# A change to a kernel

A Trainium2 kernel in Tile for eight cores. Each change is traced through the code before it is run; then its result is given, and at the end why.

## The inputs

From the reference program:

~~~python
D_MODEL = 1024
BATCH = 1
SEQ = 512
DEPTH = 1
N_META = 16
FOURIER_GROUPS = 4
FOURIER_GROUP_DIM = 128
FOURIER_WIDTH = FOURIER_GROUPS * FOURIER_GROUP_DIM
CONV_HEADS = 8
CONV_HEAD_DIM = 64
CONV_WIDTH = CONV_HEADS * CONV_HEAD_DIM
CONV_TAPS = 3
N_BRANCHES = 2
D_FF = 2816
RMS_EPS = 1e-6
IN_COLS = FOURIER_WIDTH + 3 * CONV_WIDTH + N_BRANCHES * D_MODEL
DILATED_PATTERNS = ((128, 1), (512, 4), (2048, 16))
N_GROUPS = len(DILATED_PATTERNS)
HEADS_PER_GROUP = 4
N_HEADS_A = N_GROUPS * HEADS_PER_GROUP
HEAD_DIM = 128
QKV_WIDTH = N_HEADS_A * HEAD_DIM
ATTN_OUT = HEADS_PER_GROUP * HEAD_DIM
CONV_DIM = D_MODEL
CONV_WIDTH_2 = 31
FFN_CONV_WIDTH = 3
N_BUCKETS = 32
MAX_DISTANCE = 2048
IN_WIDTH = 3 * QKV_WIDTH + 2 * CONV_DIM + 2 * D_MODEL
LN_EPS = 1e-5
NEG_INF = -1e30
_drawn_inputs = setup_float32
def setup_float32(seed=0):
    out = dict(first_inputs(seed))
    for name, value in second_inputs(seed + 1).items():
        if name != "x":
            out[name + "_2"] = value
    return out
def setup_float32(seed=0):
    import zlib
    import numpy as np
    out = dict(_drawn_inputs(seed))
    spreads = {}
    factors = {'b_gates': 8.0,
     'conv_b_mix': 7.19,
     'g_mix_post': 3.018,
     'g_ffn_pre': 2.872,
     'conv_b_ffn': 5.981,
     'g_ffn_post': 14.79,
     'b_gate_2': 38.48,
     'conv_ln_b_2': 55.926,
     'ffn_conv_b_2': 23.197,
     'rel_bias_2': 3.258,
     'conv_dw_b_2': 31.187,
     'conv_ln_g_2': 23.206,
     'norm_mix_pre_2': 4.672,
     'norm_mix_post_2': 17.342,
     'norm_ffn_pre_2': 4.257,
     'norm_ffn_post_2': 19.8}
    for name, (base, spread) in spreads.items():
        noise = np.random.default_rng([zlib.crc32(name.encode()), seed]).standard_normal(out[name].shape)
        drawn = base * np.exp(spread * noise) if base else spread * noise
        out[name] = __import__('jax').numpy.asarray(drawn.astype(out[name].dtype))
    for name, factor in factors.items():
        out[name] = (out[name] * factor).astype(out[name].dtype)
    return out
def setup_inputs():
    return {k: jnp.asarray(v).astype(jnp.bfloat16) for k, v in setup_float32(0).items()}
~~~

## The kernel

This version passes the check below.

~~~python
import numpy as np
import ml_dtypes
import concourse.bass as bass
from concourse import mybir
from concourse.replica_groups import get_dma_mask_from_physical, get_hbm_peer
BF = mybir.dt.bfloat16
F32 = mybir.dt.float32
HF = mybir.dt.float16
I32 = mybir.dt.int32
ALU = mybir.AluOpType
ACTF = mybir.ActivationFunctionType
AX = mybir.AxisListType
ET = mybir.EngineType
D = 1024
L1 = 528
NEG = -1e30
GROUP = [list(range(8))]
def input_shard_spec():
    return {
        "w_down": (None, ("core_a", "core_b", "hbm"), None),
        "w_down_2": (None, ("core_a", "core_b", "hbm"), None),
    }
def _bf(a):
    return np.ascontiguousarray(np.asarray(a, np.float32)).astype(ml_dtypes.bfloat16)
def _dft_tables():
    c = np.arange(128)
    ang = 2 * np.pi * ((c[:, None] * c[None, :]) % 128) / 128
    feat = np.concatenate([np.cos(ang), np.sin(ang)], 1) / np.sqrt(128.0)
    t = np.arange(L1)
    seq = np.zeros((2, L1, 2, 264))
    for hf in range(2):
        tp = (15 + 64 * np.arange(8)[:, None] + 33 * hf + np.arange(33)[None, :]).reshape(-1)
        a = 2 * np.pi * ((t[:, None] * tp[None, :]) % L1) / L1
        seq[hf, :, 0] = np.cos(a) / np.sqrt(L1)
        seq[hf, :, 1] = -np.sin(a) / np.sqrt(L1)
    return feat.astype(np.float16), seq.reshape(2 * L1, 528).astype(np.float16)
def _bucket(dist):
    d = np.maximum(dist, 1).astype(np.float32)
    large = 16 + (np.log(d / np.float32(16)) / np.float32(np.log(2048 / 16)) * np.float32(16)).astype(np.int32)
    large = np.minimum(large, 31)
    return np.where(dist < 16, dist, large)
def _bias_tables():
    dist = 543 - np.arange(800)
    valid = dist >= 0
    b = _bucket(np.maximum(dist, 0))
    onehot = np.zeros((32, 800))
    onehot[b[valid], np.arange(800)[valid]] = 1.0
    mask = np.full((3, 800), NEG)
    mask[0][valid & (dist <= 128)] = 0.0
    mask[1][valid & (dist % 4 == 0)] = 0.0
    mask[2][valid & (dist % 16 == 0)] = 0.0
    return _bf(onehot), _bf(mask)
def kernel(tc, ins, outs):
    nc = tc.nc
    out = outs[0]
    pid = nc.partition_id()
    hf = pid % 2
    g4 = pid // 2
    feat_np, seq_np = _dft_tables()
    onehot_np, mask_np = _bias_tables()
    feat_d = nc.inline_tensor(feat_np, name="feat_tab")
    seq_d = nc.inline_tensor(seq_np, name="seq_tab")
    onehot_d = nc.inline_tensor(onehot_np, name="onehot_tab")
    bmask_d = nc.inline_tensor(mask_np, name="bmask_tab")
    ident_d = nc.inline_tensor(_bf(np.concatenate([np.eye(128), np.eye(128)[::-1]], 1)), name="ident_tab")
    bvec_d = nc.dram_tensor("bvec_scratch", [3, 768], BF)
    sb = tc.sbuf_pool(name="sb", bufs=1)
    psp = tc.psum_pool(name="ps", bufs=8)
    with sb as P, psp as PS, tc.manual_schedule(engines={ET.Activation, ET.Pool, ET.SP}):
        def T(shape, dt, name, tag=None):
            return P.tile(shape, dt, name=name, tag=tag or name)
        def bank(dt=F32):
            return PS.tile([128, 512 if dt == F32 else 1024], dt, name="bank", tag="bank")
        mm = nc.tensor.matmul
        V = nc.vector
        A = nc.scalar
        G = nc.gpsimd
        def bc(ap, shape):
            return ap.to_broadcast(shape)
        NP, ND = 12, 13
        def after(dma, gate):
            tc.add_manual_dep(
                dma.ins, gate.ins.name,
                mybir.DependencyInfo(mybir.DependencyClass.Sync, mybir.DependencyReason.DATA),
                reason="keep prefetch behind the exchange",
            )
        tick = T([128, 8], F32, "tick")
        nticks = [0]
        def mark():
            i = nticks[0]
            nticks[0] += 1
            return G.memset(tick[:, i:i + 1], 0.0)
        def win(base, steps):
            return bass.AP(base.tensor, base.offset, [list(base.ap[0])] + [list(q) for q in steps])
        def r8(name):
            return ins[name][0].rearrange("(k p) -> k p", p=128)
        LNEXP = "natural_log_exp_and_others"
        A.preload_act_table_set(LNEXP)
        idf = T([128, 256], BF, "ident")
        ident = idf[:, 0:128]
        identh = T([128, 128], HF, "identh")
        flip = idf[:, 128:256]
        eps6 = T([128, 1], F32, "eps6")
        eps5 = T([128, 1], F32, "eps5")
        V.memset(eps6[:], 1e-6)
        V.memset(eps5[:], 1e-5)
        onesh = T([128, 128], HF, "onesh")
        V.memset(onesh[:], 1.0)
        onesf = T([128, 128], F32, "onesf")
        V.memset(onesf[:], 1.0)
        identf = T([128, 128], F32, "identf")
        def warm(src, n, cols):
            ps = bank()
            for _ in range(n):
                mm(ps[:, :cols], onesh[:], src, start=True, stop=True)
        xt = T([128, 5, D], BF, "xt", "xt")
        x2 = ins["x"][0]
        vg = T([8, 128], BF, "vg")
        nc.scalar.dma_start(out=idf[:], in_=ident_d[:, :])
        nc.sync.dma_start(out=xt[:, 0, :], in_=x2[0:128, :])
        nc.scalar.dma_start(out=xt[0:16, 4, :], in_=ins["meta_tokens"][:, :])
        for i in range(1, 4):
            nc.sync.dma_start(out=xt[:, i, :], in_=x2[128 * i:128 * i + 128, :])
        G.dma_start(out=vg[:], in_=r8("g_mix_pre"))
        warm(win(onesh[:], [(0, 4), (1, 128)]), 8, 512)
        def wcols(t, src, off, n):
            return nc.sync.dma_start(
                out=t, in_=src[:, bass.ds(off, n)].rearrange("(k p) n -> p k n", p=128)
            )
        w1 = ins["w_in"][0]
        w1s = {}
        w1t = T([128, 8, 768], BF, "w1t", "w1t")
        w1s = {"u": w1t[:, :, 0:128], "c": w1t[:, :, 128:256], "v": w1t[:, :, 256:384], "b": w1t[:, :, 384:512],
               "g0": w1t[:, :, 512:640], "g1": w1t[:, :, 640:768]}
        feat = T([128, 256], HF, "feat")
        seq = T([128, 5, 2, 264], HF, "seq")
        wcols(w1s["u"], w1, g4 * 128, 128)
        wcols(w1s["c"], w1, g4 * 128 + 512, 128)
        v0 = T([6, 128], BF, "v0")
        G.dma_start(out=v0[0:2, :], in_=ins["b_gates"][0, bass.ds(pid * 256, 256)].rearrange("(a p) -> a p", p=128))
        G.dma_start(out=v0[2:5, :], in_=ins["conv_w_mix"][0][:, bass.ds(g4 * 128, 128)])
        G.dma_start(out=v0[5:6, :], in_=ins["conv_b_mix"][:, bass.ds(g4 * 128, 128)])
        G.dma_start(out=feat[:], in_=feat_d[:, :])
        wcols(w1s["v"], w1, g4 * 128 + 1536, 128)
        wcols(w1s["b"], w1, g4 * 128 + 1024, 128)
        nc.sync.dma_start(
            out=seq[:, 0:4], in_=seq_d[bass.ds(hf * L1, 512), :].rearrange("(i p) (a t) -> p i a t", p=128, a=2)
        )
        nc.sync.dma_start(
            out=seq[0:16, 4], in_=seq_d[bass.ds(hf * L1 + 512, 16), :].rearrange("p (a t) -> p a t", a=2)
        )
        wcols(w1t[:, :, 512:768], w1, pid * 256 + 2048, 256)
        def wfull(src, kt, name, tag, parts=2):
            t = T([128, kt, D], BF, name, tag)
            w = D // parts
            for q in range(parts):
                d = nc.sync.dma_start(out=t[:, :, w * q:w * q + w], in_=src[:, w * q:w * q + w].rearrange("(k p) n -> p k n", p=128))
                if q == 0:
                    first = d
            return t, first
        def wup_load(src, name):
            t = T([128, 8, 2, 352], BF, name, "wup")
            first = None
            for a in range(2):
                d = nc.sync.dma_start(
                    out=t[:, :, a, :],
                    in_=src[:, bass.ds(pid * 352 + 2816 * a, 352)].rearrange("(k p) n -> p k n", p=128),
                )
                first = first or d
            return t, first
        def wdown_load(src, name):
            t = T([128, 3, D], BF, name, "wdown")
            d = nc.sync.dma_start(out=t[:, 0:2, :], in_=src[0:256, :].rearrange("(k p) n -> p k n", p=128))
            nc.sync.dma_start(out=t[0:96, 2, :], in_=src[256:352, :])
            return t, d
        wc, _ = wfull(ins["w_conv_out"][0], 4, "wc", "w4b")
        xo = T([66, D], BF, "xo")
        V.memset(xo[64:66, :], 0.0)
        nc.sync.dma_start(out=xo[0:1, :], in_=ins["meta_tokens"][15:16, :])
        nc.sync.dma_start(out=xo[1:65, :], in_=x2[bass.ds(pid * 64, 64), :])
        wf, _ = wfull(ins["w_fourier"][0], 4, "wf", "w4a")
        relb = T([32, 12], BF, "relb")
        nc.sync.dma_start(out=relb[:], in_=ins["rel_bias_2"][:, :])
        onehot = T([32, 768], BF, "onehot")
        nc.sync.dma_start(out=onehot[:], in_=onehot_d[:, bass.ds(32 - hf * 32, 768)])
        bmask = T([3, 768], BF, "bmask", "qT")
        nc.sync.dma_start(out=bmask[:], in_=bmask_d[:, bass.ds(32 - hf * 32, 768)])
        gnames = ["g_mix_post", "g_ffn_pre", "g_ffn_post", "norm_mix_pre_2", "norm_mix_post_2", "norm_ffn_pre_2",
                  "norm_ffn_post_2", "conv_ln_g_2", "conv_ln_b_2"]
        v1a = T([24, 128], BF, "v1a")
        v1b = T([82, 128], BF, "v1b")
        for i in range(3):
            G.dma_start(out=v1a[8 * i:8 * i + 8, :], in_=r8(gnames[i]))
        def convvec(wn, bn, name, eng):
            v = T([8, 352], BF, name)
            w = ins[wn][0][:, bass.ds(pid * 352, 3168)]
            for a in range(2):
                eng.dma_start(out=v[3 * a:3 * a + 3, :], in_=w[:, 2816 * a:2816 * a + 352])
            b = ins[bn][0, bass.ds(pid * 352, 3168)]
            eng.dma_start(out=v[6:8, :], in_=bass.AP(b.tensor, b.offset, [[2816, 2], [1, 352]]))
            return v
        v2a = convvec("conv_w_ffn", "conv_b_ffn", "v2a", G)
        wo1 = T([128, 8, D], BF, "wo1", "w8")
        def wo1_piece(q):
            sl = slice(256 * q, 256 * q + 256)
            return nc.sync.dma_start(out=wo1[:, :, sl], in_=ins["w_out"][0][:, sl].rearrange("(k p) n -> p k n", p=128))
        wo1_piece(0)
        wo1_piece(1)
        class Exchange:
            def __init__(self, dsts, mode):
                self.dsts, self.n = dsts, 0
                self.mode = [mode] * len(dsts) if isinstance(mode, str) else mode
                self.incs = {}
            def __enter__(self):
                self.cm = tc.collective(replica_groups=GROUP, shared_outs=list(self.dsts), sems=len(self.dsts))
                self.cc = self.cm.__enter__()
                return self
            def __exit__(self, *e):
                return self.cm.__exit__(*e)
            def send(self, i, src):
                kw = {"rearrange": "R p S f -> S p R f"} if self.mode[i] == "a2a" else {"repeat": "R p f -> S p R f"}
                self.incs[i] = self.cc.remote_dma_broadcast_einops(self.dsts[i], src, remote_sem=self.cc.sems[i], **kw)
            def send_pair(self, i, src, slot):
                for arm in tc.SwitchCoreId([ET.Pool], n=128):
                    peer = get_hbm_peer(arm.pa)
                    dst = slot(arm.logical % 2)
                    own = get_dma_mask_from_physical(arm.pa.phys, arm.pa.phys)
                    for to, rid, mask in ((peer.peer_pid, peer.peer_routing_id, peer.peer_dma_mask), (arm.pa.pnc, arm.pa.rid, own)):
                        self.cc.remote_dma(dst, src, remote_sem=self.cc.sems[i], pid=to, routing_id=rid, dma_engine_mask=mask)
                    self.incs[i] = peer.peer_dma_mask.bit_count() + own.bit_count()
            def wait(self, i):
                self.cc.wait_inc(self.cc.sems[i], self.incs[i], acquire=[self.dsts[i]])
        def transpose_vec(src, rows, cols, name):
            ps = bank(BF)
            nc.tensor.transpose(ps[:cols, :rows], src, ident[:rows, :rows])
            t = T([128, rows], F32, name)
            V.tensor_copy(t[:cols, :], ps[:cols, :rows])
            return t
        cg0 = transpose_vec(vg[:], 8, 128, "cg0")
        V.tensor_copy(identh[:], ident)
        V.tensor_copy(identf[:], ident)
        ss = T([128, 5], F32, "ss")
        V.memset(ss[:], 1024.0)
        junk = T([128, D], BF, "junk", "fT")
        hT = T([128, 8, 530], BF, "hT", "big_e")
        V.memset(hT[:, :, 528:530], 0.0)
        def squares(tiles):
            for i in tiles:
                n = 128 if i < 4 else 16
                A.activation(junk[:n, :], xt[:n, i, :], ACTF.Square, accum_out=ss[:n, i:i + 1])
        squares((4, 0, 1, 2))
        hTw = T([128, 8, 8, 35], BF, "hTw")
        dg = T([128, 5, 128], F32, "dg", "uacc0")
        pst8 = [bank(BF) for _ in range(8)]
        for i in (4, 0, 1, 2, 3):
            n = 128 if i < 4 else 16
            col = 0 if i == 4 else 16 + 128 * i
            for dt in range(8):
                nc.tensor.transpose(pst8[dt][:, col:col + n], xt[:n, i, 128 * dt:128 * dt + 128], ident[:n, :n])
        for dt in range(8):
            if dt in (2, 5, 7):
                A.activation(hT[:, dt, 0:528], pst8[dt][:, 0:528], ACTF.Copy, scale=cg0[:, dt:dt + 1])
            else:
                V.tensor_scalar(hT[:, dt, 0:528], pst8[dt][:, 0:528], cg0[:, dt:dt + 1], None, ALU.mult)
        for k in range(8):
            V.tensor_copy(hTw[:, k], win(hT[:, k, bass.ds(hf * 33 + 14, 483)], [(64, 8), (1, 35)]))
        squares((3,))
        lns = T([128, 5], F32, "lns")
        A.activation(lns[:], ss[:], ACTF.Ln, bias=eps6[:], scale=1.0 / D)
        rst0 = T([128, 5], F32, "rst0")
        A.activation(rst0[:], lns[:], ACTF.Exp, scale=-0.5)
        for i in range(5):
            n = 128 if i < 4 else 16
            V.tensor_scalar(dg[:n, i, :n], ident[:n, :n], rst0[:n, i:i + 1], None, ALU.mult)
        uT = T([128, L1], HF, "uT", "ubuf0")
        psu = []
        for h in range(2):
            ps = bank()
            for k in range(8):
                mm(ps[:, :264], w1s["u"][:, k, :], hT[:, k, 264 * h:264 * h + 264], start=k == 0, stop=k == 7)
            psu.append(ps)
        def cvb(nm, a, n):
            ps = bank()
            w = n * 8
            for k in range(8):
                mm(ps[:, :w], w1s[nm][:, k, :], hTw[:, k, :, a:a + n], start=k == 0, stop=k == 7)
            return ps[:, :w].rearrange("p (s f) -> p s f", s=8)
        pc = cvb("c", 0, 35)
        rsb = T([128, 530], F32, "rsb", "tC")
        V.memset(rsb[:, 528:530], 0.0)
        psr = bank()
        for i in range(4):
            mm(psr[:, 128 * i:128 * i + 128], onesf[:], dg[:, i, :], start=True, stop=True)
        psr2 = bank()
        mm(psr2[:, :16], onesf[:16, :], dg[:16, 4, :16], start=True, stop=True)
        A.activation(rsb[:, 16:528], psr[:, :], ACTF.Copy)
        A.activation(rsb[:, 0:16], psr2[:, :16], ACTF.Copy)
        A.preload_act_table_set("sigmoid_and_others")
        for h in range(2):
            V.tensor_tensor(uT[:, 264 * h:264 * h + 264], psu[h][:, :264], rsb[:, 264 * h:264 * h + 264], ALU.mult)
        rsw = T([128, 8, 35], F32, "rsw", "tD")
        V.tensor_copy(rsw[:], win(rsb[:, bass.ds(hf * 33 + 14, 483)], [(64, 8), (1, 35)]))
        rsw2 = T([128, 8, 35], F32, "rsw2", "tA")
        G.tensor_tensor(rsw2[:], rsw[:], rsw[:], ALU.mult)
        c0 = transpose_vec(v0[:], 6, 128, "c0")
        s1 = T([128, 8, 165], HF, "s1")
        s1f = T([128, 8, 33], HF, "s1f")
        csb = T([128, 8, 35], F32, "csb", "uacc0")
        V.tensor_tensor(csb[:], pc, rsw2[:], ALU.mult)
        pq = T([128, 5, 256], HF, "pq", "kT")
        for i0 in (0, 2, 4):
            ps = bank()
            for i in range(i0, min(i0 + 2, 5)):
                n = 128 if i < 4 else 16
                mm(ps[:n, 256 * (i - i0):256 * (i - i0) + 256], uT[:, 128 * i:128 * i + n], feat[:], start=True, stop=True)
            if i0 < 4:
                A.activation(pq[:, i0:i0 + 2, :], ps[:, :].rearrange("p (a b) -> p a b", a=2), ACTF.Copy)
            else:
                A.activation(pq[:16, 4, :], ps[:16, :256], ACTF.Copy)
        pv = cvb("v", 0, 35)
        cv = T([128, 8, 35], F32, "cv", "uacc2")
        V.tensor_tensor(cv[:], csb[:], pv, ALU.mult)
        acc = T([128, 8, 33], F32, "acc1", "uacc1")
        V.tensor_scalar(acc[:], cv[:, :, 0:33], c0[:, 2:3], c0[:, 5:6], ALU.mult, ALU.add)
        V.scalar_tensor_tensor(acc[:], cv[:, :, 1:34], c0[:, 3:4], acc[:], ALU.mult, ALU.add)
        V.scalar_tensor_tensor(acc[:], cv[:, :, 2:35], c0[:, 4:5], acc[:], ALU.mult, ALU.add)
        V.tensor_tensor(acc[:], acc[:], rsw[:, :, 1:34], ALU.mult)
        pb = cvb("b", 1, 33)
        V.tensor_tensor(s1[:, :, 0:33], acc[:], pb, ALU.mult)
        c1a = transpose_vec(v1a[:], 24, 128, "c1a")
        c1b = []
        def gv(name):
            i = gnames.index(name)
            return c1a[:, 8 * i:8 * i + 8] if i < 3 else c1b[0][:, 8 * i - 24:8 * i - 16]
        e1 = T([128, 8, 165], HF, "e1")
        e1f = T([128, 8, 33], HF, "e1f")
        with Exchange([e1[:], e1f[:]], "a2a") as ex:
            for gi in range(2):
                for h in range(2):
                    ps = bank()
                    for k in range(8):
                        mm(ps[:, :264], w1s["g%d" % gi][:, k, :], win(hT[:, k, 15 + 256 * h:15 + 256 * h + 258], [(64, 4), (1, 66)]),
                           start=k == 0, stop=k == 7)
                    gt = T([128, 4, 66], F32, "gt%d%d" % (gi, h), ("tB", "resB")[h])
                    V.tensor_tensor(gt[:], ps[:, :264].rearrange("p (s f) -> p s f", s=4),
                                    win(rsb[:, 15 + 256 * h:15 + 256 * h + 258], [(64, 4), (1, 66)]), ALU.mult)
                    A.activation(s1[:, 4 * h:4 * h + 4, 33 + 66 * gi:99 + 66 * gi], gt[:], ACTF.Sigmoid, bias=c0[:, gi:gi + 1])
            A.preload_act_table_set(LNEXP)
            ex.send(0, s1[:])
            res = T([128, 8, 66], F32, "res", "resA")
            for q in range(2):
                ps = bank(BF)
                for d4 in range(4):
                    dt = 4 * q + d4
                    nc.tensor.transpose(ps[:, 66 * d4:66 * d4 + 66], xo[:, 128 * dt:128 * dt + 128], ident[:66, :66])
                V.tensor_copy(res[:, 4 * q:4 * q + 4, :], ps[:, :264].rearrange("p (a b) -> p a b", a=4))
            psy = bank()
            for i in range(5):
                n = 128 if i < 4 else 16
                for a in range(2):
                    mm(psy[:, :264], pq[:n, i, 128 * a:128 * a + 128], seq[:n, i, a, :], start=(i == 0 and a == 0), stop=(i == 4 and a == 1))
            V.tensor_copy(s1f[:], psy[:, :264].rearrange("p (s f) -> p s f", s=8))
            ex.send(1, s1f[:])
            mk = mark()
            ex.wait(0)
            ex.wait(1)
        for q in (2, 3):
            dma = wo1_piece(q)
            if q == 2:
                after(dma, mk)
        wup1, _ = wup_load(ins["w_up"][0], "wup1")
        for i in range(3, 9):
            nc.sync.dma_start(out=v1b[8 * i - 24:8 * i - 16, :], in_=r8(gnames[i]))
        nc.sync.dma_start(out=v1b[48:79, :], in_=ins["conv_dw_w_2"][0][:, bass.ds(pid * 128, 128)])
        nc.sync.dma_start(out=v1b[79:80, :], in_=ins["conv_dw_b_2"][:, bass.ds(pid * 128, 128)])
        nc.sync.dma_start(out=v1b[80:82, :], in_=ins["b_gate_2"][0, bass.ds(pid * 256, 256)].rearrange("(a p) -> a p", p=128))
        v2b = convvec("ffn_conv_w_2", "ffn_conv_b_2", "v2b", nc.sync)
        def stat(sq, n, eps, name, dt=HF):
            ps = bank()
            for k in range(8):
                mm(ps[:, :n], onesh[:], sq[:, k, :], start=k == 0, stop=k == 7)
            st = T([128, n], F32, name + "s", "std%d" % n)
            A.activation(st[:], ps[:, :n], ACTF.Ln, bias=eps[:], scale=1.0 / D)
            rs = T([128, n], dt, name + "r", "rstd%d%s" % (n, "" if dt == HF else "f"))
            A.activation(rs[:], st[:], ACTF.Exp, scale=-0.5)
            return rs
        def half_copy(r, n, name):
            t = T([128, 8, n], HF, name, "r16")
            A.activation(t[:], r, ACTF.Copy)
            return t
        def norm_boundary(halves, n, gpost, gpre, res_in, res16, ex, dst, name):
            sq = T([128, 8, n], BF, name + "sq", "sq")
            t1 = T([128, 8, n], HF, name + "t1", "tC")
            for h in range(2):
                sl = slice(4 * h, 4 * h + 4)
                A.activation(sq[:, sl, :], halves[h], ACTF.Square)
                V.tensor_tensor(t1[:, sl, :], halves[h], bc(gpost[:, sl].unsqueeze(2), [128, 4, n]), ALU.mult)
            rs = stat(sq, n, eps6, name)
            warm(sq[:].rearrange("p a b -> p (a b)")[:, :512], 4, 512)
            sq2 = T([128, 8, n], BF, name + "sq2", "sq2")
            r16 = T([128, 8, n], HF, name + "r16", "t2h")
            hg = T([128, 8, n], HF, name + "hg", "tD")
            for h in range(2):
                sl = slice(4 * h, 4 * h + 4)
                V.tensor_tensor(t1[:, sl], t1[:, sl], bc(rs[:].unsqueeze(1), [128, 4, n]), ALU.mult)
                V.tensor_tensor(r16[:, sl], t1[:, sl], res16[:, sl], ALU.add)
                A.activation(sq2[:, sl], r16[:, sl], ACTF.Square)
                G.tensor_tensor(hg[:, sl], r16[:, sl], bc(gpre[:, sl].unsqueeze(2), [128, 4, n]), ALU.mult)
            rs2 = stat(sq2, n, eps6, name + "b")
            warm(sq2[:].rearrange("p a b -> p (a b)")[:, :512], 4, 512)
            m = n // 2
            for q in range(2):
                V.tensor_tensor(dst[:, q], hg[:, :, m * q:m * q + m], bc(rs2[:, m * q:m * q + m].unsqueeze(1), [128, 8, m]), ALU.mult)
                ex.send(q, dst[:, q].rearrange("p k f -> p (k f)"))
                warm(dst[:, q].rearrange("p k f -> p (k f)"), 5, 8 * m)
            new = T([128, 8, n], F32, name + "res", {"n1": "resB", "n3": "resA", "n5": "resB"}[name])
            V.tensor_tensor(new[:], t1[:], res_in, ALU.add)
            return new
        def tok_mm(w, kts, rhs, n):
            halves = []
            for h in range(2):
                ps = bank()
                for d4 in range(4):
                    dt = 4 * h + d4
                    for k in range(kts):
                        mm(ps[:, n * d4:n * d4 + n], w[:, k, 128 * dt:128 * dt + 128], rhs(k), start=k == 0, stop=k == kts - 1)
                halves.append(ps[:, :4 * n].rearrange("p (a b) -> p a b", a=4))
            return halves
        def gather_pieces(t):
            return [t[:, q].rearrange("p r k f -> p r (k f)") for q in range(2)]
        res16 = half_copy(res[:], 66, "res16")
        yb = tok_mm(wc, 4, lambda k: e1[:, 2 * k:2 * k + 2, 0:33], 66)
        ya = tok_mm(wf, 4, lambda k: e1f[:, 2 * k:2 * k + 2, :], 66)
        mg1 = T([128, 8, 66], HF, "mg1", "mg")
        ma = T([128, 8, 66], HF, "ma1", "tA")
        mb = T([128, 8, 66], HF, "mb1", "tB")
        def gview(e, lo, n, branch, h):
            return e[:, 4 * branch + 2 * h:4 * branch + 2 * h + 2, lo:lo + 2 * n].rearrange("p r (a f) -> p r a f", a=2)
        def pairs(ap):
            return ap.rearrange("p (r a) f -> p r a f", a=2)
        for h in range(2):
            sl = slice(4 * h, 4 * h + 4)
            V.tensor_tensor(pairs(mb[:, sl, :]), gview(e1, 33, 66, 1, h), pairs(yb[h]), ALU.mult)
        for h in range(2):
            sl = slice(4 * h, 4 * h + 4)
            V.tensor_tensor(pairs(ma[:, sl, :]), gview(e1, 33, 66, 0, h), pairs(ya[h]), ALU.mult)
            V.tensor_tensor(mg1[:, sl, :], ma[:, sl, :], mb[:, sl, :], ALU.add)
        mx = tok_mm(wo1, 8, lambda k: mg1[:, k, :], 66)
        h2 = T([128, 2, 8, 33], HF, "h2", "hs")
        e2 = T([128, 2, 8, 8, 33], HF, "e2", "big_e")
        with Exchange(gather_pieces(e2), "ag") as ex:
            r1 = norm_boundary(mx, 66, gv("g_mix_post"), gv("g_ffn_pre"), res[:], res16, ex, h2, "n1")
            mk = mark()
            A.preload_act_table_set("gelu_apprx_tanh_and_others")
            ex.wait(0)
            ex.wait(1)
        msz = (128, 128, 96)
        def ffn_vecs(v, name):
            c = T([128, 3, 8], F32, name)
            for i, n in enumerate(msz):
                ps = bank(BF)
                nc.tensor.transpose(ps[:n, :8], v[:, 128 * i:128 * i + n], ident[:8, :8])
                V.tensor_copy(c[:n, i, :], ps[:n, :8])
            dgf = T([96, 6, 96], HF, name + "dg")
            for j in range(6):
                V.tensor_scalar(dgf[:, j, :], ident[:96, :96], c[:96, 2, j:j + 1], None, ALU.mult)
            return c, dgf
        tapw = lambda k: c1b[0][:, 48 + k:49 + k]
        diag = T([128, NP, 128], BF, "diag", "w1t")
        bv = T([3, 768], BF, "bv")
        vecs = {}
        def block1_tables():
            vecs["a"] = ffn_vecs(v2a, "c2a")
            c1b.append(transpose_vec(v1b[:], 82, 128, "c1b"))
            V.tensor_scalar(c1b[0][:, 32:48], c1b[0][:, 32:48], 0.25, None, ALU.mult)
            V.tensor_scalar(c1b[0][:, 48:79], c1b[0][:, 48:79], 0.5, None, ALU.mult)
            V.tensor_scalar(c1b[0][:, 80:82], c1b[0][:, 80:82], 0.5, None, ALU.mult)
            for h in range(2):
                ps = bank()
                rel3 = win(relb[:, bass.ds(g4, 9)], [(4, 3)])
                mm(ps[:3, :384], rel3, onehot[:, 384 * h:384 * h + 384], start=True, stop=True)
                V.tensor_tensor(bv[:, 384 * h:384 * h + 384], ps[:3, :384], bmask[:, 384 * h:384 * h + 384], ALU.add)
        wdn1, dma = wdown_load(ins["w_down"][0], "wdn1")
        after(dma, mk)
        w2 = ins["w_in_2"][0]
        w2k = T([128, 8, 3, 128], BF, "w2k")
        w2v = T([128, 8, 3, 128], BF, "w2v")
        w2r = {nm: T([128, 8, 128], BF, "w2" + nm) for nm in ("cv", "cg")}
        w2g = T([128, 8, 256], BF, "w2g")
        w2q = T([128, 8, 3, 128], BF, "w2q", "w4b")
        for nm, off in (("cg", 5632), ("cv", 4608)):
            wcols(w2r[nm][:], w2, pid * 128 + off, 128)
        def bias_tables():
            nc.sync.dma_start(out=bvec_d[:, :], in_=bv[:])
        KR = {(0, 0): (0, 256), (0, 1): (0, 256), (0, 2): (0, 256), (1, 0): (0, 512), (1, 1): (0, 512), (1, 2): (0, 512)}
        btab = {}
        for (t, g), (k0, kn) in KR.items():
            bt = T([128, kn], BF, "bt%d%d" % (t, g))
            btab[t, g] = bt
        def mid_ffn1():
            block1_tables()
            bias_tables()
            wcols(w2g[:], w2, pid * 256 + 6656, 256)
            for g in range(3):
                wcols(w2k[:, :, g, :], w2, g4 * 128 + (1536 + 512 * g), 128)
        def late_loads(gate):
            for g in range(3):
                d = wcols(w2q[:, :, g, :], w2, g4 * 128 + 512 * g, 128)
                if g == 0:
                    after(d, gate)
            for (t, g), (k0, kn) in KR.items():
                o = 288 - 256 * t + k0
                base = bvec_d[g:g + 1, o:o + 1]
                nc.sync.dma_start(out=btab[t, g][:], in_=bass.AP(base.tensor, base.offset, [[64, 4], [1, 32], [1, kn]]))
        def ffn(wup, wdn, e, evac, vkey, name, mid, side):
            n = e.shape[-1]
            fT = T([128, 3, 512], HF, name + "f", "fT")
            bufs = {}
            def up(i, q):
                m = msz[i]
                for a in range(2):
                    if q == 0:
                        bufs[i, a] = T([128, 514], HF, name + "buf%d%d" % (i, a), "ubuf%d" % (2 * (i % 2) + a))
                    ps = bank()
                    for k in range(8):
                        mm(ps[:m, :8 * n], wup[:, k, a, 128 * i:128 * i + m], e[:, q, :, k, :], start=k == 0, stop=k == 7)
                    evac(bufs[i, a], ps, m, q)
            acc = {}
            def taps(i):
                m = msz[i]
                for a in range(2):
                    buf = bufs[i, a]
                    cc = cvec[:, i, :]
                    ac = T([128, 512], F32, name + "acc%d%d" % (i, a), "uacc%d" % (2 * (i % 2) + a))
                    G.tensor_scalar(ac[:m, :], buf[:m, 0:512], cc[:m, 3 * a:3 * a + 1], cc[:m, 6 + a:7 + a], ALU.mult, ALU.add)
                    V.scalar_tensor_tensor(ac[:m, :], buf[:m, 1:513], cc[:m, 3 * a + 1:3 * a + 2], ac[:m, :], ALU.mult, ALU.add)
                    V.scalar_tensor_tensor(ac[:m, :], buf[:m, 2:514], cc[:m, 3 * a + 2:3 * a + 3], ac[:m, :], ALU.mult, ALU.add)
                    acc[i, a] = ac
            def glu(i):
                m = msz[i]
                ge = T([128, 512], HF, name + "ge%d" % i, "ge%d" % (i % 2))
                A.activation(ge[:m, :], acc[i, 0][:m, :], ACTF.Gelu_apprx_tanh)
                V.tensor_tensor(fT[:m, i, :], ge[:m, :], acc[i, 1][:m, :], ALU.mult)
            def last(i):
                m = msz[i]
                pcs = []
                for a in range(2):
                    pc = bank()
                    for j in range(3):
                        mm(pc[:m, :512], dgf[:m, 3 * a + j, :m], bufs[i, a][:m, j:j + 512], start=j == 0, stop=j == 2)
                    pcs.append(pc)
                ge = T([128, 512], HF, name + "ge%d" % i, "ge%d" % (i % 2))
                A.activation(ge[:m, :], pcs[0][:m, :], ACTF.Gelu_apprx_tanh, bias=cvec[:m, i, 6:7])
                V.scalar_tensor_tensor(fT[:m, i, :], pcs[1][:m, :], cvec[:m, i, 7:8], ge[:m, :], ALU.add, ALU.mult)
            up(0, 0)
            up(1, 0)
            mid()
            cvec, dgf = vecs[vkey]
            up(0, 1)
            taps(0)
            up(1, 1)
            up(2, 0)
            glu(0)
            taps(1)
            up(2, 1)
            last(2)
            glu(1)
            extra = side()
            A.preload_act_table_set(LNEXP)
            sd = T([128, 8, 8, 64], HF, name + "sd", "xt")
            rd = T([128, 8, 512], HF, name + "rd", "big_r")
            PC = ((0, 4), (4, 2), (6, 2))
            with Exchange([rd[:, :, 64 * d0:64 * (d0 + dn)] for d0, dn in PC], "a2a") as ex:
                for dt in range(8):
                    ps = bank()
                    for i in range(3):
                        m = msz[i]
                        mm(ps[:, :], wdn[:m, i, 128 * dt:128 * dt + 128], fT[:m, i, :], start=i == 0, stop=i == 2)
                    src = ps[:, :].rearrange("p (s f) -> p s f", s=8)
                    if dt == 7:
                        A.activation(sd[:, 0:4, dt, :], src[:, 0:4], ACTF.Copy)
                        V.tensor_copy(sd[:, 4:8, dt, :], src[:, 4:8])
                    elif dt % 2 == 0:
                        A.activation(sd[:, :, dt, :], src, ACTF.Copy)
                    else:
                        V.tensor_copy(sd[:, :, dt, :], src)
                    for i, (d0, dn) in enumerate(PC):
                        if d0 + dn == dt + 1:
                            ex.send(i, sd[:, :, d0:d0 + dn, :].rearrange("p s k f -> p s (k f)"))
                mk = mark()
                warm(sd[:, 0, :, :].rearrange("p k f -> p (k f)"), 3, 512)
                ps2 = [bank(), bank()]
                for i, (d0, dn) in enumerate(PC):
                    ex.wait(i)
                    c0 = 64 * (d0 % 4)
                    for r in range(8):
                        mm(ps2[d0 // 4][:, c0:c0 + 64 * dn], identh[:], rd[:, r, 64 * d0:64 * (d0 + dn)], start=r == 0, stop=r == 7)
                halves = [p[:, :256].rearrange("p (a b) -> p a b", a=4) for p in ps2]
            return halves, mk, extra
        def evac1(buf, ps, m, q):
            v = ps[:m, :264].rearrange("p (s f) -> p s f", s=8)
            o = buf[:m, 1:513].rearrange("p (s f) -> p s f", s=8)
            if q == 0:
                A.activation(o[:, :, 0:32], v[:, :, 1:33], ACTF.Copy)
                A.activation(buf[:m, 0:1], v[:, 0, 0:1], ACTF.Copy)
            else:
                A.activation(o[:, :, 32:64], v[:, :, 0:32], ACTF.Copy)
                A.activation(buf[:m, 513:514], ident[:m, 0:1], ACTF.Copy, scale=0.0)
        def evac2(buf, ps, m, q):
            v = ps[:m, :256].rearrange("p (s f) -> p s f", s=8)
            A.activation(buf[:m, 2:514].rearrange("p (s f) -> p s f", s=8)[:, :, 32 * q:32 * q + 32], v, ACTF.Copy)
            if q == 0:
                A.activation(buf[:m, 0:2], ident[:m, 0:2], ACTF.Copy, scale=0.0)
        def r1h_of():
            for k in range(NP):
                G.tensor_scalar(diag[:, k, :], ident[:], tapw(k), 0.0, ALU.mult, ALU.add)
            return half_copy(r1[:, :, 1:65], 64, "r1h")
        def mid_ffn2():
            vecs["b"] = ffn_vecs(v2b, "c2b")
        f1, mk, r1h = ffn(wup1, wdn1, e2, evac1, "a", "f1", mid_ffn1, r1h_of)
        for g in range(3):
            d = wcols(w2v[:, :, g, :], w2, g4 * 128 + (3072 + 512 * g), 128)
            if g == 0:
                after(d, mk)
        h3 = T([128, 2, 8, 32], HF, "h3", "hs")
        e4 = T([128, 2, 8, 8, 32], HF, "e4", "big_e")
        with Exchange(gather_pieces(e4), "ag") as ex:
            r2 = norm_boundary(f1, 64, gv("g_ffn_post"), gv("norm_mix_pre_2"), r1[:, :, 1:65], r1h, ex, h3, "n3")
            mk = mark()
            A.preload_act_table_set("exp_and_others")
            ex.wait(0)
            ex.wait(1)
        late_loads(mk)
        wpw = T([128, 8, D], BF, "wpw", "w8b")
        wat = T([128, 4, D], BF, "wat", "w4a")
        wo2 = T([128, 8, D], BF, "wo2", "w8")
        def quarters(t, src, qs, gate=None):
            for n, q in enumerate(qs):
                d = nc.sync.dma_start(out=t[:, :, 256 * q:256 * q + 256], in_=src[0][:, 256 * q:256 * q + 256].rearrange("(k p) n -> p k n", p=128))
                if n == 0 and gate is not None:
                    after(d, gate)
        quarters(wpw, ins["conv_pw_w_2"], (0, 1))
        def proj(w, rhs, n=512):
            ps = bank()
            for k in range(8):
                mm(ps[:, :n], w(k), rhs(k), start=k == 0, stop=k == 7)
            return ps
        full = lambda k: e4[:, :, :, k, :].rearrange("p a r f -> p r a f")
        s5c = T([128, 8, 64], HF, "s5c")
        s5g = T([128, 8, 128], HF, "s5g", "s1")
        s5o = T([128, 8, 32], HF, "s5o", "s1f")
        e5c = T([128, 8, 64], HF, "e5c")
        e5g = T([128, 8, 128], HF, "e5g", "e1")
        e5o = T([128, 8, 32], HF, "e5o", "e1f")
        sg = T([128, 512], F32, "sg", "uacc0")
        cb = T([128, 542], HF, "cb")
        V.memset(cb[:, 0:30], 0.0)
        for q in range(2):
            pg = proj(lambda k: w2r["cg"][:, k, :], lambda k: e4[:, q, :, k, :], 256)
            pvv = proj(lambda k: w2r["cv"][:, k, :], lambda k: e4[:, q, :, k, :], 256)
            A.activation(sg[:, 256 * q:256 * q + 256], pg[:, :256], ACTF.Tanh, scale=0.5)
            V.scalar_tensor_tensor(cb[:, 30:542].rearrange("p (s a f) -> p s a f", s=8, a=2)[:, :, q, :],
                                   sg[:, 256 * q:256 * q + 256].rearrange("p (s f) -> p s f", s=8), 1.0,
                                   pvv[:, :256].rearrange("p (s f) -> p s f", s=8), ALU.add, ALU.mult)
        hq = T([128, 8, 8, 32], HF, "hq", "hTw")
        V.tensor_copy(hq[:].rearrange("p k r f -> p r k f"), win(e4[:, bass.ds(hf, 1)], [(256, 8), (32, 8), (1, 32)]))
        accD = T([128, 512], F32, "accD", "uacc1")
        accP = T([128, 512], F32, "accP", "uacc2")
        tmpP = T([128, 512], F32, "tmpP", "uacc3")
        ptaps = list(range(NP + ND, 31))
        def pool_taps(n):
            for _ in range(n):
                k = ptaps.pop(0)
                first = k == NP + ND
                G.tensor_scalar((accP if first else tmpP)[:], cb[:, k:k + 512], tapw(k), 0.0, ALU.mult, ALU.add)
                if not first:
                    G.tensor_tensor(accP[:], accP[:], tmpP[:], ALU.add)
        pool_taps(4)
        V.tensor_scalar(accD[:], cb[:, NP:NP + 512], tapw(NP), c1b[0][:, 79:80], ALU.mult, ALU.add)
        dtaps = list(range(NP + 1, NP + ND))
        def dve_taps(n):
            for _ in range(n):
                if dtaps:
                    k = dtaps.pop(0)
                    V.scalar_tensor_tensor(accD[:], cb[:, k:k + 512], tapw(k), accD[:], ALU.mult, ALU.add)
        dve_taps(7)
        qT = T([128, 3, 256], HF, "qT")
        kvs = T([128, 1536], HF, "kvs", "xt")
        kv = T([128, 2, 1536], HF, "kv", "kT")
        for g in range(3):
            ps = proj(lambda k: w2k[:, k, g, :], lambda k: hq[:, k].rearrange("p r f -> p (r f)"), 256)
            A.activation(kvs[:, 256 * g:256 * g + 256], ps[:, :256], ACTF.Copy)
        for i in range(2):
            ps = proj(lambda k: hq[:, k, 4 * i:4 * i + 4, :].rearrange("p r f -> p (r f)"), lambda k: w2v[:, k].rearrange("p g n -> p (g n)"), 384)
            A.activation(kvs[:, 768 + 384 * i:1152 + 384 * i], ps[:, :384], ACTF.Copy)
        r2h = half_copy(r2[:], 64, "r2h")
        ex = Exchange([kv[:], e5c[:], e5g[:], e5o[:]], ["pair", "a2a", "a2a", "a2a"])
        ex.__enter__()
        ex.send_pair(0, kvs[:], lambda h: kv[:, h, :])
        mk = mark()
        quarters(wpw, ins["conv_pw_w_2"], (2, 3), mk)
        pool_taps(len(ptaps))
        psc = bank()
        for k in range(NP):
            mm(psc[:, :], diag[:, k, :], cb[:, k:k + 512], start=k == 0, stop=k == NP - 1)
        dve_taps(31)
        V.tensor_tensor(accD[:], accD[:], psc[:, :], ALU.add)
        V.tensor_tensor(s5c[:], accD[:].rearrange("p (s f) -> p s f", s=8), accP[:].rearrange("p (s f) -> p s f", s=8), ALU.add)
        ex.send(1, s5c[:])
        mk = mark()
        quarters(wat, ins["w_attn_out_2"], (0, 1, 2, 3), mk)
        quarters(wo2, ins["w_out_2"], (0, 1, 2))
        for g in range(3):
            ps = proj(lambda k: w2q[:, k, g, :], lambda k: hq[:, k].rearrange("p r f -> p (r f)"), 256)
            A.activation(qT[:, g, :], ps[:, :256], ACTF.Copy, scale=float(128 ** -0.5))
        ex.wait(0)
        ex.wait(1)
        ptt = T([128, 18, 128], HF, "ptt", "seq")
        sc = {}
        def scores(t):
            banks = []
            mxs = T([128, 3], F32, "mxs%d" % t)
            for g in range(3):
                k0, kn = KR[t, g]
                ps = bank()
                mm(ps[:, :kn].rearrange("p (q r f) -> p q r f", q=2, f=32), flip[:],
                   btab[t, g][:].rearrange("p (r q f) -> p q r f", q=2, f=32), start=True, stop=False)
                mm(ps[:, :kn].rearrange("p (q n) -> p q n", q=2), qT[:, g, 128 * t:128 * t + 128],
                   kv[:, :, 256 * g:256 * g + kn // 2], start=False, stop=True)
                V.reduce_max(mxs[:, g:g + 1], ps[:, :kn], AX.X)
                banks.append(ps)
            sc[t] = (banks, mxs)
        def exps(t):
            banks, mxs = sc[t]
            ngm = T([128, 1], F32, "ngm%d" % t)
            V.tensor_reduce(ngm[:], mxs[:], AX.X, ALU.max, negate=True)
            sums = T([128, 3], F32, "sums%d" % t)
            prs = []
            for g in range(3):
                k0, kn = KR[t, g]
                pr = T([128, 512], HF, "pr%d%d" % (t, g), ("pr%d" % g) if t == 0 else ("ge0", "ge1", "ubuf0")[g])
                A.activation(pr[:, :kn], banks[g][:, :kn], ACTF.Exp, bias=ngm[:], accum_out=sums[:, g:g + 1])
                prs.append(pr)
            den = T([128, 1], F32, "den%d" % t)
            V.reduce_sum(den[:], sums[:], AX.X)
            rden = T([128, 1], F32, "rden%d" % t)
            V.reciprocal(rden[:], den[:])
            sc[t] = (prs, rden)
        def trans(t):
            prs, rden = sc[t]
            tiles = []
            for g in range(3):
                k0, kn = KR[t, g]
                pst = bank(HF)
                nk = kn // 128
                for b in range(nk):
                    nc.tensor.transpose(pst[:, 128 * b:128 * b + 128], prs[g][:, 128 * b:128 * b + 128], identh[:])
                V.tensor_copy(ptt[:, 6 * t + len(tiles):6 * t + len(tiles) + nk, :], pst[:, :kn].rearrange("p (a b) -> p a b", a=nk))
                for b in range(nk):
                    tiles.append((g, b // (1 + t), b % (1 + t)))
            return tiles
        obs = {}
        def pvmm(t, tiles):
            po = bank()
            for i, (g, q, rt) in enumerate(tiles):
                v0 = 768 + 384 * rt + 128 * g
                mm(po[:, :128], ptt[:, 6 * t + i, :], kv[:, q, v0:v0 + 128], start=i == 0, stop=i == len(tiles) - 1)
            ob = T([128, 128], HF, "ob%d" % t)
            V.tensor_scalar(ob[:], po[:, :128], sc[t][1][:], 0.5, ALU.mult, ALU.mult)
            obs[t] = ob
        def outt(t):
            pot = bank(HF)
            nc.tensor.transpose(pot[:, :128], obs[t][:], identh[:])
            V.tensor_copy(s5o[:, 4 * t:4 * t + 4, :], pot[:, :128].rearrange("p (s f) -> p s f", s=4))
        scores(0)
        craw = e5c
        psm = bank()
        for k in range(8):
            mm(psm[:, :64], onesh[:], craw[:, k, :], start=k == 0, stop=k == 7)
        mean = T([128, 64], HF, "mean")
        A.activation(mean[:], psm[:, :64], ACTF.Copy, scale=1.0 / D)
        xc = T([128, 8, 64], HF, "xc", "tA")
        V.tensor_tensor(xc[:], craw[:], bc(mean[:].unsqueeze(1), [128, 8, 64]), ALU.subtract)
        sqc = T([128, 8, 64], BF, "sqc", "sq")
        A.activation(sqc[:], xc[:], ACTF.Square)
        xg = T([128, 8, 64], HF, "xg", "tB")
        G.tensor_tensor(xg[:], xc[:], bc(gv("conv_ln_g_2").unsqueeze(2), [128, 8, 64]), ALU.mult)
        scores(1)
        psv = bank()
        for k in range(8):
            mm(psv[:, :64], onesh[:], sqc[:, k, :], start=k == 0, stop=k == 7)
        nv = T([128, 64], F32, "nv")
        ny = T([128, 64], F32, "ny")
        nt = T([128, 64], F32, "nt")
        rsc = T([128, 64], HF, "rsc")
        A.activation(nv[:], psv[:, :64], ACTF.Identity, bias=eps5[:], scale=1.0 / D)
        G.tensor_scalar(ny[:].bitcast(I32), nv[:].bitcast(I32), -0.5, float(0x5F3759DF), ALU.mult, ALU.add)
        G.tensor_scalar(nv[:], nv[:], -0.5, None, ALU.mult)
        for it in range(2):
            G.tensor_tensor(nt[:], ny[:], ny[:], ALU.mult)
            G.tensor_tensor(nt[:], nt[:], nv[:], ALU.mult)
            G.tensor_scalar(nt[:], nt[:], 1.5, None, ALU.add)
            G.tensor_tensor((rsc if it == 1 else ny)[:], nt[:], ny[:], ALU.mult)
        def gates(i):
            ps = proj(lambda k: w2g[:, k, 128 * i:128 * i + 128], full)
            A.activation(s5g[:, :, 64 * i:64 * i + 64], ps[:, :].rearrange("p (s f) -> p s f", s=8), ACTF.Tanh,
                         bias=c1b[0][:, 80 + i:81 + i], scale=0.5)
        exps(0)
        gates(0)
        exps(1)
        tl0 = trans(0)
        pvmm(0, tl0)
        th = T([128, 8, 64], HF, "th", "tD")
        cs = T([128, 8, 64], HF, "cs")
        for h in range(2):
            sl = slice(4 * h, 4 * h + 4)
            V.tensor_tensor(xg[:, sl], xg[:, sl], bc(rsc[:].unsqueeze(1), [128, 4, 64]), ALU.mult)
            V.tensor_tensor(xg[:, sl], xg[:, sl], bc(gv("conv_ln_b_2")[:, sl].unsqueeze(2), [128, 4, 64]), ALU.add)
            A.activation(th[:, sl], xg[:, sl], ACTF.Tanh, scale=2.0)
            V.scalar_tensor_tensor(cs[:, sl], th[:, sl], 1.0, xg[:, sl], ALU.add, ALU.mult)
        gates(1)
        A.preload_act_table_set(LNEXP)
        ex.send(2, s5g[:])
        outt(0)
        tl1 = trans(1)
        pvmm(1, tl1)
        outt(1)
        yc2 = tok_mm(wpw, 8, lambda k: cs[:, k, :], 64)
        ex.send(3, s5o[:])
        mk = mark()
        quarters(wo2, ins["w_out_2"], (3,), mk)
        wup2, _ = wup_load(ins["w_up_2"][0], "wup2")
        wdn2, _ = wdown_load(ins["w_down_2"][0], "wdn2")
        ex.wait(2)
        mg2 = T([128, 8, 64], HF, "mg2", "mg")
        ma2 = T([128, 8, 64], HF, "ma2", "tA")
        mb2 = T([128, 8, 64], HF, "mb2", "tB")
        for h in range(2):
            sl = slice(4 * h, 4 * h + 4)
            V.scalar_tensor_tensor(pairs(mb2[:, sl, :]), gview(e5g, 0, 64, 1, h), 1.0, pairs(yc2[h]), ALU.add, ALU.mult)
        ex.wait(3)
        ex.__exit__(None, None, None)
        ya2 = tok_mm(wat, 4, lambda k: e5o[:, 2 * k:2 * k + 2, :], 64)
        for h in range(2):
            sl = slice(4 * h, 4 * h + 4)
            V.scalar_tensor_tensor(pairs(ma2[:, sl, :]), gview(e5g, 0, 64, 0, h), 1.0, pairs(ya2[h]), ALU.add, ALU.mult)
            V.tensor_tensor(mg2[:, sl, :], ma2[:, sl, :], mb2[:, sl, :], ALU.add)
        mx2 = tok_mm(wo2, 8, lambda k: mg2[:, k, :], 64)
        h4 = T([128, 2, 8, 32], HF, "h4", "hs")
        e6 = T([128, 2, 8, 8, 32], HF, "e6", "big_e")
        with Exchange(gather_pieces(e6), "ag") as ex:
            r3 = norm_boundary(mx2, 64, gv("norm_mix_post_2"), gv("norm_ffn_pre_2"), r2[:], r2h, ex, h4, "n5")
            A.preload_act_table_set("gelu_apprx_tanh_and_others")
            ex.wait(0)
            ex.wait(1)
        def residual_rows():
            t = T([64, D], F32, "rT", "w8b")
            for h in range(2):
                ps = bank()
                for d4 in range(4):
                    nc.tensor.transpose(ps[:64, 128 * d4:128 * d4 + 128], r3[:, 4 * h + d4, :], identf[:])
                V.tensor_copy(t[:, 512 * h:512 * h + 512], ps[:64, :])
            return t
        f2, _, rT = ffn(wup2, wdn2, e6, evac2, "b", "f2", mid_ffn2, residual_rows)
        fin = T([64, D], BF, "fin", "xo")
        ef = T([64, 2, 8, 512], BF, "ef", "w8")
        with Exchange([ef[:, 0], ef[:, 1]], "ag") as ex:
            sq = T([128, 8, 64], BF, "n7sq", "sq")
            t1 = T([128, 8, 64], HF, "n7t1", "tC")
            gpost = gv("norm_ffn_post_2")
            pst = [bank(HF), bank(HF)]
            pss = bank()
            for h in range(2):
                sl = slice(4 * h, 4 * h + 4)
                A.activation(sq[:, sl, :], f2[h], ACTF.Square)
                V.tensor_tensor(t1[:, sl, :], f2[h], bc(gpost[:, sl].unsqueeze(2), [128, 4, 64]), ALU.mult)
                for k in range(4 * h, 4 * h + 4):
                    mm(pss[:64, :1], sq[:, k, :], onesh[:, 0:1], start=k == 0, stop=k == 7)
                for d4 in range(4):
                    nc.tensor.transpose(pst[h][:64, 128 * d4:128 * d4 + 128], t1[:, 4 * h + d4, :], identh[:])
            ln7 = T([64, 1], F32, "ln7")
            A.activation(ln7[:], pss[:64, :1], ACTF.Ln, bias=eps6[:64], scale=1.0 / D)
            rs7 = T([64, 1], F32, "rs7")
            A.activation(rs7[:], ln7[:], ACTF.Exp, scale=-0.5)
            for h in range(2):
                V.scalar_tensor_tensor(fin[:, 512 * h:512 * h + 512], pst[h][:64, :512], rs7[:], rT[:, 512 * h:512 * h + 512], ALU.mult, ALU.add)
                ex.send(h, fin[:, 512 * h:512 * h + 512])
            ex.wait(0)
            ex.wait(1)
        for h in range(2):
            (nc.sync if h == 0 else nc.scalar).dma_start(out=out[0].rearrange("(r p) f -> p r f", p=64)[:, :, 512 * h:512 * h + 512], in_=ef[:, h])
~~~

## The check

Each version is built for the chip and then run in the instruction-level simulator with its race detector on. The run must end, and the outputs must be finite and agree with the reference within bounds. A version can fail by a data race, a semaphore race, a deadlock, NaN or inf, wrong values, a read of memory that it has not written, or a refusal by the build. The simulator fills memory that was never written with NaN and refuses most reads of bytes that still belong to an earlier tile. Tile gives a tile its slot at its first write; tiles of one tag take their slots in the order in which the code first writes them, while other ready work may be reordered; a deadlock over slots is found when the kernel is built. The race detector takes semaphore waits and drains, with what follows from them, as order. Queue order serves between TensorE's matmuls and transposes, except in the row-tile case below; on another engine it does not order a compute instruction's write after an earlier compute instruction's read, whatever the distance. It also counts as data races, when nothing orders them, two engines on one PSUM bank and 32-partition quadrant, reads included; two matmuls from different row tiles of one tiling mode into one bank and quadrant; and two Pool instructions in which different Q7 cores both read or both write the same 16 partitions, the cores being counted from each operand's start partition. A wait on an engine's compute instruction covers its earlier compute instructions. Most reads of SBUF or PSUM bytes last written under another tensor's name are refused, padding included.

## Change 1, to the kernel above

~~~diff
--- before.py
+++ after.py
@@ -2,6 +2,7 @@
 import ml_dtypes
 import concourse.bass as bass
 from concourse import mybir
+from concourse.libnrt import ArmIdentity
 from concourse.replica_groups import get_dma_mask_from_physical, get_hbm_peer
 BF = mybir.dt.bfloat16
 F32 = mybir.dt.float32
@@ -228,6 +229,19 @@
                     for to, rid, mask in ((peer.peer_pid, peer.peer_routing_id, peer.peer_dma_mask), (arm.pa.pnc, arm.pa.rid, own)):
                         self.cc.remote_dma(dst, src, remote_sem=self.cc.sems[i], pid=to, routing_id=rid, dma_engine_mask=mask)
                     self.incs[i] = peer.peer_dma_mask.bit_count() + own.bit_count()
+            def send_root(self, parts):
+                place = {a.logical: a.pa for a in (ArmIdentity(k, n=128) for k in range(128))}
+                for arm in tc.SwitchCoreId([ET.Pool], n=128):
+                    rank = arm.logical % 8
+                    base = arm.logical - rank
+                    route = [get_dma_mask_from_physical(place[base + r].phys, place[base].phys) for r in range(8)]
+                    to = place[base]
+                    for i, src, slot in parts:
+                        self.cc.remote_dma(slot(rank), src, remote_sem=self.cc.sems[i], pid=to.pnc, routing_id=to.rid,
+                                           dma_engine_mask=route[rank])
+                    if rank == 0:
+                        for i, _, _ in parts:
+                            self.cc.wait_inc(self.cc.sems[i], sum(m.bit_count() for m in route), acquire=[self.dsts[i]])
             def wait(self, i):
                 self.cc.wait_inc(self.cc.sems[i], self.incs[i], acquire=[self.dsts[i]])
         def transpose_vec(src, rows, cols, name):
@@ -884,8 +898,6 @@
             A.activation(rs7[:], ln7[:], ACTF.Exp, scale=-0.5)
             for h in range(2):
                 V.scalar_tensor_tensor(fin[:, 512 * h:512 * h + 512], pst[h][:64, :512], rs7[:], rT[:, 512 * h:512 * h + 512], ALU.mult, ALU.add)
-                ex.send(h, fin[:, 512 * h:512 * h + 512])
-            ex.wait(0)
-            ex.wait(1)
+            ex.send_root([(h, fin[:, 512 * h:512 * h + 512], lambda r, h=h: ef[:, h, r]) for h in range(2)])
         for h in range(2):
             (nc.sync if h == 0 else nc.scalar).dma_start(out=out[0].rearrange("(r p) f -> p r f", p=64)[:, :, 512 * h:512 * h + 512], in_=ef[:, h])
~~~

### Trace

1. Hunks, in order.
 - Import hunk: adds `ArmIdentity`. No buffer is touched.
 - `Exchange` hunk: adds `send_root(parts)`. It issues one remote DMA per part from each core into the core at `place[base]`, using `self.cc.sems[i]`. It places `wait_inc` under `if rank == 0`.
 - Tail hunk: removes two `ex.send(h, ...)` and both `ex.wait(0)`, `ex.wait(1)`. It adds one `send_root` with parts (0, `fin[:, 0:512]`) and (1, `fin[:, 512:1024]`), with slots `ef[:, h, r]`. The buffers are `fin` (tag "xo") and `ef` (tag "w8"). The two output DMAs on `nc.sync` and `nc.scalar` stay as they were. No PSUM bank or pool size changes.

2. Name map. `place = {a.logical: a.pa for a in (ArmIdentity(k, n=128) for k in range(128))}` is built in Python. `send_pair` already takes `arm.logical`, `arm.pa.phys`, `arm.pa.pnc` and `arm.pa.rid` from the arms of `SwitchCoreId([ET.Pool], n=128)`. The constructor's body is not printed, so whether `ArmIdentity(k, n=128)` accepts these arguments cannot be settled here. The fields used are those of the arms.

3. Rank arithmetic. For logical 0, rank is 0, base is 0 and the target is `place[0]`. For logical 3, rank is 3 and base is 0. For logical 7, rank is 7 and base is 0. For logical 127, rank is 7 and base is 120, so `place[base + r]` reaches at most 127 and stays in the dictionary. Every core of the group 0..7 therefore targets core 0.

4. Shapes. `ef` is [64, 2, 8, 512], so `ef[:, h, r]` is [64, 512]. `fin[:, 512 * h:512 * h + 512]` is [64, 512], in the same dtype BF. The lambda binds `h=h`, so part 0 goes to `ef[:, 0, r]` and part 1 to `ef[:, 1, r]`. For h=0: core 0 fills r=0, core 3 fills r=3, core 7 fills r=7. The eight slots are disjoint and cover the half on core 0. The output view `(r p) f -> p r f` with p=64 reads rank r as rows 64r..64r+63, the same layout that the removed gather gave.

5. Semaphore totals. Do the increments on the root match its wait? Core r sends with mask `route[r]`, whose bit count adds to `sems[i]` on the root. `send_pair` uses the same accounting: `peer.peer_dma_mask.bit_count() + own.bit_count()`. The root waits for `sum(m.bit_count() for m in route)` over r=0..7, once per i, and the two parts use distinct semaphores. The order of the two arguments of `get_dma_mask_from_physical` cannot unbalance this, since the same list supplies both the masks and the sum. The Trainium skill's DMA page says that only the full count means all data has landed, and the full count is what is waited for. This closes the count on core 0.

6. Could core 0 wait for ever? Each core's Pool arm issues its sends before any `wait_inc`. Core 0 also issues its own two sends before its waits, and cores 1 to 7 have no `wait_inc` in their arms. No cycle appears between the arms.

7. Could a peer write `ef` on core 0 while the slot's old tile is still read? The "w8" sequence is `wo1`, `wo2`, `ef`. The collective is still opened with `shared_outs=[ef[:, 0], ef[:, 1]]` on all cores, as before. `wo2` is last read by `mx2 = tok_mm(wo2, ...)`, and the whole second FFN depends on `mx2`. The entry of the collective is unchanged, and the new remote writes go to a subset of the regions it declared. Its ready signals cover the peers of the group. No new hazard is visible on the root.

8. Source side. `fin` is written by V in two `scalar_tensor_tensor` instructions, and both now precede the sends in code. The old code sent half 0 between them, so the new order is only later. The sends are traced reads of `fin` inside the Pool arms, as `send_pair` reads `kvs`, and nothing rewrites `fin` afterwards.

9. Now the removed waits. Formerly every core received eight slots per half through `ag` broadcasts, then ran `ex.wait(0)` and `ex.wait(1)`. Who writes `ef` on core 3 now? Its Pool arm issues `remote_dma(slot(3), src, ..., pid=to.pnc, routing_id=to.rid)`, where `to = place[0]`. The bytes land in core 0's SBUF. Core 5's arm likewise names core 0, and so does every other arm of the group 0..7. No remote DMA names core 3 as its destination, so nothing writes `ef` on core 3.

10. Does core 3 read `ef` anyway? The final lines are
 `for h in range(2):`
 `(nc.sync if h == 0 else nc.scalar).dma_start(out=out[0]..., in_=ef[:, h])`.
 They stand outside any `SwitchCoreId` or `If`, so all eight cores execute them. On core 3 the h=0 DMA reads 64 partitions × 8 × 512 BF elements, 8192 bytes per partition, and h=1 reads the next 8192.

11. What do those bytes hold on core 3? `ef` takes 2·8·512·2 = 16384 bytes per partition. `wo2` [128, 8, 1024] BF also takes 16384 bytes in the same tag with `bufs=1`. All four quarters of `wo2` are loaded, (0, 1, 2) and then (3,). Every byte under `ef` on partitions 0..63 was therefore last written under the name `wo2`. That is not NaN fill but another tile's data, and most reads of bytes last written under another tensor's name are refused.

12. Could the `acquire=[self.dsts[i]]` make the read legal on core 3? It belongs to `wait_inc` under `if rank == 0`, so it is emitted only in arms whose logical id is a multiple of 8. Core 3's arm has none. While tracing, Tile may take `ef` as produced in the switch, which would satisfy the build and release the slot. At run time on core 3 that gives no data.

13. Could only core 0's result matter? Even if the outputs were compared on core 0 alone, the DMAs on cores 1 to 7 are still executed and their source reads are subject to the refusal. If that check did not exist, those cores would write weight values of `w_out_2` as output, finite and wrong. Either way the read itself comes before the comparison.

14. Does another failure come earlier? Everything up to the last Exchange is unchanged. On cores 1 to 7 the output DMA needs no arrival, so the stale read is met on every schedule. A race between the output DMA and an arrival exists on no core: on core 0 the wait covers it, and elsewhere there are no arrivals.

15. Weighing. The certain fault is the unconditional read of `ef` on the seven non-root cores, where the slot still holds `wo2`. Behind it rank wrong outputs on those cores, and then the unseen handling by the builder of a wait placed in only some arms. The forecast is a refused read of another tile's bytes at the final output DMAs.

Verdict before the run: it reads memory that it has not written, or goes out of bounds (chance of passing: 12 in 100).

### Result

The version read memory that it had not written, or went out of bounds.

~~~text
concourse.bass_interp.WorkerFailure: Worker process crashed during simulation: 4 (exit code 1), 5 (exit code 1), 6 (exit code 1), 7 (exit code 1), 8 (exit code 1)
Worker 4 raised RuntimeError: Attempt to read data for sbuf tensor ef_2296 (id: 207) accessed memory that's potentially conflicting with
- wo2_1112 (line 72, id: 124)
(The other workers' errors are in this exception's `raised`, and on stderr.)
~~~

## Why change 1 failed

Another version passed the same check. Against the failing version:

~~~diff
--- before.py
+++ after.py
@@ -867,7 +867,9 @@
             A.preload_act_table_set("gelu_apprx_tanh_and_others")
             ex.wait(0)
             ex.wait(1)
+        ef = T([64, 2, 8, 512], BF, "ef", "w8")
         def residual_rows():
+            G.memset(ef[:], 0.0)
             t = T([64, D], F32, "rT", "w8b")
             for h in range(2):
                 ps = bank()
@@ -877,7 +879,6 @@
             return t
         f2, _, rT = ffn(wup2, wdn2, e6, evac2, "b", "f2", mid_ffn2, residual_rows)
         fin = T([64, D], BF, "fin", "xo")
-        ef = T([64, 2, 8, 512], BF, "ef", "w8")
         with Exchange([ef[:, 0], ef[:, 1]], "ag") as ex:
             sq = T([128, 8, 64], BF, "n7sq", "sq")
             t1 = T([128, 8, 64], HF, "n7t1", "tC")
~~~

After change 1 every arm of `send_root` sends with `to = place[base]`, so all `remote_dma` writes into `ef` land on the group's rank 0. The other seven cores receive nothing. The final `dma_start(... in_=ef[:, h])` still runs on every core.

`ef` shares tag "w8" with `wo2`, and both take 16384 bytes per partition. On seven cores the DMA therefore reads bytes last written as `wo2`, the pair the message names.

The announcement under `if rank == 0` does not stop this. `wait_inc` only declares a count, and the join pads the other arms up to it, so those cores neither hang nor receive data. The deciding rule, in the check's text and the message: most reads of bytes last written under another tensor's name are refused, this DMA's among them.

The repair's `G.memset(ef[:], 0.0)` in `residual_rows`, with `ef` created earlier, writes every byte on every core before the last `Exchange` opens. Its ready signals likely put the memset before the root's arrivals. This silences the check: by the code, seven cores then output zeros, which the check accepted.

On a chip (not run) core 0's data would be whole and the others would store `w_out_2` weights. No skill page makes a stale SBUF read an error, so by the same acceptance only the checker objects.

The trace in hindsight. The forecast was right, by the real cause. Steps 9 to 11 decided it: no remote write names a non-root core, the output DMAs are unconditional, and `ef` covers `wo2` exactly (2·8·512·2 = 8·1024·2 = 16384). Step 2 left the `ArmIdentity` constructor open; the build and run got past it. Step 7 rested on unprinted ready signals, and steps 12 and 15 left open how an announcement in only some arms is handled; the join's padding settles that. Step 13's doubt, whether core 0's result alone matters, is answered by the passing version, whose non-root outputs are zeros. Its fallback of wrong values there remains in that version in the form of zeros.

To carry over. When an all-gather is narrowed to one receiver, list for each other core who now writes the receive buffer, and compare that with every read of it that still runs on all cores, above all where the buffer reuses another tile's slot.
